# A change to a kernel

A Trainium2 kernel in Tile. Each change is traced through the code before it is run; then its result is given, and at the end why.

## The inputs

From the reference program:

~~~python
D_MODEL = 1024
BATCH = 1
SEQ = 2048
DEPTH = 1
DEC_BATCH = 1
DEC_SEQ = 256
PAST_LEN = 128
HEAD_DIM = 64
M_HEADS = 8
M_WIDTH = M_HEADS * HEAD_DIM
A_HEADS = 8
A_KV_HEADS = 2
A_WIDTH = A_HEADS * HEAD_DIM
KV_WIDTH = A_KV_HEADS * HEAD_DIM
MIX_WIDTH = M_WIDTH + A_WIDTH
N_GATES = 4 * M_HEADS
IN_COLS = 4 * M_WIDTH + N_GATES + A_WIDTH + 2 * KV_WIDTH
D_FF = 2816
CONV_W = 3
GRID_W = 64
CHUNK = 64
Q_BLOCK = 128
ROPE_THETA = 10000.0
EPS = 1e-6
kernel_name = "hybrid_mlstm_gqa_convffn_encoder"
_drawn_inputs = setup_inputs
def setup_inputs(seed: int = 0) -> dict:
    key = jax.random.key(seed)
    ks = jax.random.split(key, 20)
    nrm = jax.random.normal
    f32 = jnp.float32
    forget_bias = jnp.tile(jnp.linspace(3.0, 6.0, M_HEADS, dtype=f32), 2)
    b_gates = jnp.concatenate([
        0.1 * nrm(ks[0], (DEPTH, 2 * M_HEADS), f32),
        forget_bias[None] + 0.1 * nrm(ks[1], (DEPTH, 2 * M_HEADS), f32),
    ], axis=-1)
    conv_center = jnp.array([0.0, 1.0, 0.0], f32).reshape(1, 3, 1)
    return {
        "x_prompt": nrm(ks[2], (BATCH, SEQ, D_MODEL), f32),
        "x_sample": nrm(ks[3], (DEC_BATCH, DEC_SEQ, D_MODEL), f32),
        "w_in": nrm(ks[4], (DEPTH, D_MODEL, IN_COLS), f32) * D_MODEL ** -0.5,
        "b_gates": b_gates,
        "mh_norm_w": 1.0 + 0.05 * nrm(ks[5], (DEPTH, M_WIDTH), f32),
        "q_norm_w": 1.0 + 0.05 * nrm(ks[6], (DEPTH, HEAD_DIM), f32),
        "k_norm_w": 1.0 + 0.05 * nrm(ks[7], (DEPTH, HEAD_DIM), f32),
        "w_out": nrm(ks[8], (DEPTH, MIX_WIDTH, D_MODEL), f32) * MIX_WIDTH ** -0.5,
        "norm1_w": 1.0 + 0.05 * nrm(ks[9], (DEPTH, D_MODEL), f32),
        "norm2_w": 1.0 + 0.05 * nrm(ks[10], (DEPTH, D_MODEL), f32),
        "w_up": nrm(ks[11], (DEPTH, D_MODEL, 2 * D_FF), f32) * D_MODEL ** -0.5,
        "conv_w": conv_center + 0.3 * nrm(ks[12], (DEPTH, CONV_W, 2 * D_FF), f32),
        "conv_b": 0.01 * nrm(ks[13], (DEPTH, 2 * D_FF), f32),
        "w_down": nrm(ks[14], (DEPTH, D_FF, D_MODEL), f32) * D_FF ** -0.5,
        "final_norm_w": 1.0 + 0.05 * nrm(ks[15], (D_MODEL,), f32),
    }
def setup_inputs(seed=0):
    import zlib
    import numpy as np
    out = dict(_drawn_inputs(seed))
    spreads = {}
    factors = {'q_norm_w': 8.0, 'k_norm_w': 8.0, 'conv_b': 7.639, 'mh_norm_w': 3.215}
    for name, (base, spread) in spreads.items():
        noise = np.random.default_rng([zlib.crc32(name.encode()), seed]).standard_normal(out[name].shape)
        drawn = base * np.exp(spread * noise) if base else spread * noise
        out[name] = __import__('jax').numpy.asarray(drawn.astype(out[name].dtype))
    for name, factor in factors.items():
        out[name] = (out[name] * factor).astype(out[name].dtype)
    return out
~~~

## The kernel

This version passes the check below. Parts that the changes do not touch are left out, as marked.

~~~python
from contextlib import ExitStack, nullcontext
import numpy as np
import concourse.bass as bass
import concourse.tile as tile
from concourse import mybir
from concourse.masks import make_identity
F32 = mybir.dt.float32
F32R = mybir.dt.float32r
AF = mybir.ActivationFunctionType
ALU = mybir.AluOpType
AX = mybir.AxisListType
PSUM = bass.MemoryType.PSUM
DRAM = bass.MemoryType.DRAM
P = 128
D = 1024
NCC = D // P
T1, T2 = 2048, 256
T = T1 + T2
NT = T // P
NT1 = T1 // P
HD = 64
FF = 2816
NFC = FF // P
# ... lines 24 to 32 left out
BT = 256
NB = T // BT
# ... lines 35 to 48 left out
NP = NFC // 2
CG = 384
APRI = 1000
WB = 8
# ... lines 53 to 96 left out
def split(g, hi, lo, src, r, col=None):
    nc = g.nc
    nc.sync.dma_start(r, src)
    nc.scalar.activation(hi, r, AF.Copy, scale=1.0 if col is None else col)
    if col is None:
# ... lines 102 to 109 left out
def rstd_cols(g, sp, pp, sqs, n, ptag, name, bufs=1):
    nc = g.nc
    k = n // P
    ps = pp.tile([P, 512], F32, tag=ptag, name="rs_" + name, bufs=bufs)
    for t in range(k):
        for i, sq in enumerate(sqs):
            nc.tensor.matmul(ps[:, 504 + 2 * t:506 + 2 * t], sq[:, t * P:(t + 1) * P], g.ones, start=i == 0,
                             stop=i == len(sqs) - 1)
    r = sp.tile([P, 4], F32, tag="rcol", name="rcol_" + name)[:, 0:k]
    nc.vector.tensor_scalar(r, ps[:, 504:504 + 2 * k].rearrange("p (t o) -> p t o", o=2)[:, :, 0], EPS, None, ALU.add)
    nc.gpsimd.tensor_tensor(r, r, g.mhalf[:, 0:k], ALU.pow)
    return ps, r
# ... lines 122 to 125 left out
def rstd_bc(g, sp, pp, sqs, n, ptag, name, bufs=1):
    return rstd_rows(g, *rstd_cols(g, sp, pp, sqs, n, ptag, name, bufs), n)
def phase_a(g, tc, sw, st_x, after_x, after_mm, after_pj, wm):
    nc = g.nc
    with ExitStack() as st:
        sp = st.enter_context(tc.tile_pool(name="a_s", bufs=2, reuse_waits="tile"))
        cp = st.enter_context(tc.tile_pool(name="a_c", bufs=1, reuse_waits="tile"))
        pp = st.enter_context(tc.tile_pool(name="a_p", bufs=2, space=PSUM, reuse_waits="tile"))
# ... lines 134 to 139 left out
        pp.tile([P, 2, P], F32R, tag="pk", name="place_pk")
# ... lines 141 to 147 left out
        order = list(range(NT1, NT)) + list(range(NT1))
        first = [sw.tile([P, D], F32, tag="w", name=f"first{k}", bufs=WB) for k in range(8)]
        xw = [first[k].rearrange("p (c t) -> p c t", c=NCC) for k in range(NX0)]
        xs = {}
        def front_a(i):
            n = order.index(i)
# ... lines 154 to 163 left out
        def front_c(i):
            x = xs.pop(i)
# ... lines 166 to 171 left out
            ps = pp.tile([P, 2], F32, tag="rs", name=f"rs_a{i}", bufs=2)
# ... lines 173 to 176 left out
        def weights(cs):
            for c in cs:
                r = first[NX0 + c] if NX0 + c < 8 else sx.tile([P, D], F32, tag="x", name=f"ra{c}", bufs=3)
# ... lines 180 to 201 left out
        def mm(*tiles):
            pjs = [pj_.tile([P, 1024], F32, tag="pj", name=f"pj{i}", bufs=2) for i in tiles]
            cols = ((0, 512), (512, 800))
            if tiles[0] == order[0]:
# ... lines 206 to 212 left out
            for i in tiles:
                nTs.pop(i)
# ... lines 215 to 255 left out
        def gates(i0, n):
# ... lines 257 to 270 left out
            for i in range(i0, i0 + n):
# ... lines 272 to 276 left out
                pg = pp.tile([40, 2, P], F32, tag="pk", name=f"pg{i}")
# ... lines 278 to 280 left out
        def post2(i, kz):
            pk = pp.tile([P, 2, P], F32R, tag="pk", name=f"pk{i}")
# ... lines 283 to 287 left out
        front_a(order[0])
        front_b(order[0])
        weights(range(0, 3))
        front_a(order[1])
        front_c(order[0])
        weights(range(3, 6))
        front_b(order[1])
        front_a(order[2])
        weights(range(6, NCC))
        front_c(order[1])
        front_b(order[2])
        tables()
        front_c(order[2])
        tables2(slice(0, 2))
        front_a(order[3])
        prev = None
        steps = []
        for n, i in enumerate(order):
            pj, = mm(i)
            if n:
                post2(order[n - 1], prev)
# ... lines 309 to 312 left out
            with ExitStack() as behind:
                if n + 3 < NT:
                    behind.enter_context(tc.issue_after(front_b(order[n + 3]).ins))
                    front_c(order[n + 3])
# ... lines 317 to 319 left out
                prev = post_b(i, qk, r)
# ... lines 321 to 325 left out
                if wm:
                    wm.pop(0)()
            if n + 4 < NT:
                front_a(order[n + 4])
# ... lines 330 to 332 left out
            if n % 4 == 1:
                for _ in (steps.pop() if steps else ()):
# ... lines 335 to 337 left out
        for _ in steps[0]:
            pass
        post2(order[-1], prev)
def gate_math(g, tc):
# ... lines 342 to 349 left out
    with ExitStack() as st:
        sp = st.enter_context(tc.tile_pool(name="g_s", bufs=1, side="right", reuse_waits="tile"))
        pp = st.enter_context(tc.tile_pool(name="g_p", bufs=1, space=PSUM, side="right", reuse_waits="tile"))
# ... lines 353 to 361 left out
        end = (select("e_last", [[0, P]], -(P - 1), 1), select("e_first", [[0, P]], 0, -1))
# ... lines 363 to 365 left out
        pb = pp.tile([P, 2, NT, 8], F32, tag="pb", name="pb")
# ... lines 367 to 377 left out
        for i0 in range(0, NT, 6):
            pt = pp.tile([P, 6, 64], F32, tag="pt", name=f"gpt{i0}")
# ... lines 380 to 383 left out
        nm = sp.tile([P, 2, NT, 8], F32, name="nm")
        nc.vector.tensor_tensor(nm, b.rearrange("p n b h -> p b n h"), mt, ALU.subtract)
        pe = []
        for d in range(2):
            pe.append(pp.tile([P, 2, NT, 8], F32, tag="pb" if d else "pt", name=f"pe{d}"))
            for k, t in enumerate((mt, nm)):
                nc.tensor.matmul(pe[d][:, k].rearrange("p n h -> p (n h)"), end[d],
# ... lines 391 to 418 left out
        for i0 in range(0, NT, 4):
            n = min(4, NT - i0)
            pt = pp.tile([17, 4, P], F32, tag="pt", name=f"gnt{i0}")
# ... lines 422 to 426 left out
def attention(g, tc, s1, s2, pp):
    nc = g.nc
    sp = s1
# ... lines 430 to 440 left out
    def load_kv(grp, k0, k1, after=None):
# ... lines 442 to 444 left out
        sp = s2 if n == NT1 else s1
        kv[(grp, k0)] = parts = []
        for t0 in range(0, n, 4):
# ... lines 448 to 454 left out
            if after is not None:
# ... lines 456 to 482 left out
    def prep(n):
# ... lines 484 to 491 left out
        s.nm = "%d_%d" % s.qs[0][0:2]
        qz = qzs.pop(n)
        pq = pp.tile([P, 512], F32R, tag="sc", name="pq" + s.nm)
# ... lines 495 to 500 left out
        s.mx = sp.tile([P, 4, 4], F32, tag="mx", name="mx" + s.nm, bufs=2)
        s.nsp = -(-s.nk * P // 512)
        s.todo = [(t, z) for z in range(s.nsp) for t in range(s.nq)]
        return s
    def maxstep(s):
        t, z0 = s.todo.pop(0)
        w = min(512, s.nk * P - z0 * 512)
        ps = pp.tile([P, 512], F32, tag="sc", name=f"px{s.nm}_{t}_{z0}")
        nc.tensor.matmul(ps[:, 0:w], s.qq[:, t * P:(t + 1) * P], s.kv[z0][0][:, 0:w], start=True, stop=True)
        nc.vector.tensor_reduce(s.mx[:, t, z0:z0 + 1], ps[:, 0:w], AX.X, ALU.max)
    def prep2a(s):
        nq = s.nq
        s.m4 = sp.tile([P, 4], F32, tag="m4", name="m4" + s.nm, bufs=2)
        nc.vector.tensor_reduce(s.m4[:, 0:nq], s.mx[:, 0:nq, 0:s.nsp], AX.X, ALU.max)
        s.m4r = sp.tile([P, 4], F32R, tag="m4r", name="m4r" + s.nm, bufs=2)
        nc.vector.tensor_scalar(s.m4r[:, 0:nq], s.m4[:, 0:nq], -1.0, None, ALU.mult)
    def prep2b(s):
        pr = pp.tile([P, 512], F32, tag="sc", name="pr" + s.nm)
# ... lines 519 to 522 left out
    def scores(s, kp):
        N = s.N
        parts = []
        for z in range(2):
            ps = pp.tile([P, 512], F32, tag="sc", name=f"ps{s.nm}_{kp}_{z}")[:, 0:N]
# ... lines 528 to 538 left out
    def values(s, kp, parts):
        N = s.N
        if kp == 0:
            s.pv = pp.tile([P, 512], F32, tag="pv", name="pv" + s.nm, bufs=1)
        vs = [[v[:, (2 * kp + z) % 4, :] for v in s.kv[kp // 2][2]] for z in range(2)]
        todo = [(vs[z][k], parts[z][0]) for z in range(2) for k in range(2)] + [(vs[z][0], parts[z][1]) for z in range(2)]
        for k, (v, p) in enumerate(todo):
            nc.tensor.matmul(s.pv[0:HD if k in (1, 3) else P, 0:N], v, p, start=(kp == 0 and k == 0),
                             stop=(2 * kp + 2 == s.nk and k == 5))
    def fin1(s):
        N = s.N
        s.o1 = sp.tile([HD, 512], F32, tag="o1", name="o1" + s.nm, bufs=2)
        s.rs = sp.tile([HD, 512], F32, tag="rs", name="rs" + s.nm, bufs=1)
        nc.scalar.activation(s.o1[:, 0:N], s.pv[0:HD, 0:N], AF.Copy)
        nc.scalar.activation(s.rs[:, 0:N], s.pv[HD:P, 0:N], AF.Copy)
        s.left = list(range(0, N, P))
    def fin2(s):
        if s.left:
            r = s.rs[:, s.left[0]:s.left[0] + P]
            s.left.pop(0)
            nc.vector.reciprocal(r, r)
    def fin3(s):
        N = s.N
        nc.gpsimd.tensor_tensor(s.o1[:, 0:N], s.o1[:, 0:N], s.rs[:, 0:N], ALU.mult)
        for t0, (h, q0, q1) in part(s):
            r0 = HD * (h % 2)
            nc.gpsimd.dma_start(g.mix_d[q0 // 2:q1 // 2, r0:r0 + HD, 4 + h // 2].rearrange("n p t -> p n t"),
                                s.o1[:, t0 * P:(t0 + q1 - q0) * P].rearrange("p (n t) -> p n t", t=BT))
# ... lines 567 to 574 left out
    while cur.todo:
# ... lines 576 to 580 left out
    todo, fins = [], []
    def value():
        s, kp, parts = todo.pop(0)
        values(s, kp, parts)
        if kp == s.nk // 2 - 1:
            while fins:
                fins.pop(0)()
            fin1(s)
            fins.extend([lambda: fin2(s)] * 4 + [lambda: fin3(s), lambda: fin4(s)])
    for n in range(len(hbs)):
        nxt = prep(n + 1) if n + 1 < len(hbs) else None
# ... lines 592 to 594 left out
        for kp in range(nkp):
            todo.append((cur, kp, scores(cur, kp)))
# ... lines 597 to 600 left out
            if nxt is not None and nxt.todo:
                if n == len(hbs) // 2 - 1:
                    k = 2 * (kp - 2) - (nxt.nq * nxt.nsp - len(nxt.todo))
                else:
                    k = -(-len(nxt.todo) // max(nkp - kp - (MXZ if g.alone else MXE), 1))
                for i in range(k):
                    maxstep(nxt)
                    if i % 2:
                        yield 2 * A_MAX
                if not nxt.todo:
                    prep2a(nxt)
                    ready = nxt
            if len(todo) > PLAG:
                value()
                yield 0.6 * A_PAIR
            for _ in range(1 if kp < nkp - 1 else 2):
                if fins:
                    fins.pop(0)()
        if nxt is not None and nxt.todo:
            while nxt.todo:
                maxstep(nxt)
            prep2a(nxt)
            ready = nxt
# ... lines 624 to 626 left out
        cur = nxt
    while todo:
        yield A_PAIR
        value()
    while fins:
        fins.pop(0)()
def mlstm(g, tc, s1, sp, sw, sn, pj_, pm):
    nc = g.nc
    mhw = s1.tile([P, 4], F32, tag="mhw", name="mhw", bufs=1)
# ... lines 636 to 640 left out
    def weights(p):
# ... lines 642 to 651 left out
        for b in range(NB):
            s.kT.append(s1.tile([P, BT], F32, tag="kT", name=f"mkT{p}_{b}", bufs=NB))
            s.qb.append(s1.tile([P, 2, 2, P], F32, tag="qb", name=f"qb{p}_{b}", bufs=NB))
            s.va.append(s1.tile([P, 2, 2, 65], F32, tag="va", name=f"va{p}_{b}", bufs=NB))
# ... lines 656 to 661 left out
    def proj(s, b):
        nm = f"{s.p}_{b}"
# ... lines 664 to 666 left out
        pj = pj_.tile([P, 2, BT], F32, tag="mj", name="mj" + nm, bufs=MJ)
# ... lines 668 to 675 left out
        og = s1.tile([P, 2, P], F32, tag="og", name="og" + nm, bufs=1)
        pv = pj_.tile([P, 2, BT], F32, tag="mj", name="mv" + nm, bufs=MJ)
# ... lines 678 to 680 left out
        for o in range(2):
# ... lines 682 to 684 left out
            nc.scalar.activation(og[:, o], pv[:, o, P:BT], AF.Tanh, scale=g.rch[:, i:i + 1])
        nc.gpsimd.memset(s.va[b][:, :, :, 64:65], 1.0)
        nc.scalar.dma_start(g.og_d[s.p, b], og)
    def proj_halves(s, b, w0, name):
        nm = f"{s.p}_{b}"
# ... lines 690 to 692 left out
        pj = pj_.tile([P, 2, BT], F32, tag="mj", name=name + nm, bufs=MJ)
# ... lines 694 to 697 left out
    def proj_kv(s, b):
        pj = proj_halves(s, b, 0, "mj")
        nc.scalar.activation(s.kT[b], pj[:, 0], AF.Copy)
        s.vT = s1.tile([P, BT], F32, tag="og", name=f"vT{s.p}_{b}", bufs=1)
# ... lines 702 to 710 left out
    def proj_qo(s, b):
        og = s.og[b] = s1.tile([P, BT], F32, tag="ogT", name=f"ogT{s.p}_{b}", bufs=OTB)
# ... lines 713 to 723 left out
    def projT(s, b):
        nm = f"{s.p}_{b}"
# ... lines 726 to 728 left out
        kt = s1.tile([P, 2, P], F32, tag="kt", name="mkt" + nm, bufs=1)
        nc.scalar.activation(kt, pt, AF.Copy)
        for o in range(2):
            i = 2 * b + o
            kw = s.kw[i] = s1.tile([P, 2, 2, 64], F32, tag="kw", name=f"kw{s.p}_{i}", bufs=KWB)
# ... lines 734 to 736 left out
    def upd(s, i):
        nm = f"{s.p}_{i}"
        kw = s.kw.pop(i)
# ... lines 740 to 763 left out
    def out_m(s, i, o):
# ... lines 765 to 768 left out
        if s.p < LASTP:
            if i % 2 == 0:
                s.og = s1.tile([P, 2, P], F32, tag="ogT", name=f"ogr{s.p}_{i}", bufs=OTB)
# ... lines 772 to 778 left out
    def out_b(s, i, o):
        nm = f"{s.p}_{i}"
# ... lines 781 to 791 left out
        o.s1 = sp.tile([P, 2, 2, 65], F32, tag="s1", name="s1" + nm, bufs=S1B)
        nc.vector.tensor_tensor(o.s1, pI.rearrange("p h d e -> p d h e"),
                                tm[:, i, 2, :, s.hs].unsqueeze(3).to_broadcast([P, 2, 2, 65]), ALU.mult)
    def out_c(s, i, o):
        nm = f"{s.p}_{i}"
        s1 = o.s1
# ... lines 798 to 801 left out
        nc.vector.tensor_tensor(s1, pN, s1, ALU.add)
        dn = sp.tile([P, 2, 2], F32, tag="dn", name="dn" + nm, bufs=4)
        nc.vector.scalar_tensor_tensor(dn, s1[:, :, :, 64], -1.0, s1[:, :, :, 64], ALU.mult, ALU.max)
        nc.vector.tensor_tensor(dn, dn, tm[:, i, 3, :, s.hs], ALU.max)
        nc.vector.reciprocal(dn, dn)
        nc.vector.tensor_tensor(s1[:, :, :, 0:64], s1[:, :, :, 0:64],
                                dn.unsqueeze(3).to_broadcast([P, 2, 2, 64]), ALU.mult)
        hh = o.hh = sp.tile([P, 2, 64], F32, tag="hh", name="hh" + nm, bufs=DLAG)
        nc.vector.tensor_tensor(hh, s1[:, 0, :, 0:64], s1[:, 1, :, 0:64], ALU.add)
        ms = sp.tile([P, 2], F32, tag="mms", name="mms" + nm, bufs=4)
        for h in range(2):
            nc.scalar.activation(s1[:, 0, h, 0:64], hh[:, h, :], AF.Square, scale=0.125, accum_out=ms[:, h:h + 1])
# ... lines 814 to 820 left out
    def out_d(s, i, o):
        nm = f"{s.p}_{i}"
        pT = pm.tile([P, P], F32, tag="m", name="mT" + nm)
        nc.tensor.transpose(pT, o.hh.rearrange("p h d -> p (h d)"), g.ident)
        mx = sp.tile([P, P], F32, tag="mmx", name="mmx" + nm, bufs=2)
        if s.p < LASTP:
            nc.scalar.activation(mx, pT, AF.Copy, scale=mhw[:, s.p:s.p + 1])
        else:
            nc.vector.tensor_tensor(mx, pT, s.og[i // 2][:, (i % 2) * P:(i % 2) * P + P], ALU.mult)
        (nc.scalar if s.p < LASTP else nc.sync).dma_start(g.mix_d[i // 2, :, s.p, (i % 2) * P:(i % 2) * P + P], mx)
    def proj_steps(s):
        for b in range(NB + 2):
            if b < NB:
                (proj if s.p < LASTP else proj_kv)(s, b)
                if s.p == LASTP:
                    vback(s, b)
            if 2 <= b:
                with tc.high_priority(offset=MPRI):
                    upd(s, 2 * b - 4)
                    upd(s, 2 * b - 3)
            yield (6 if s.p < LASTP else 3) if b < NB else 0.5
            if 1 <= b <= NB:
                with tc.high_priority(offset=MPRI):
                    projT(s, b - 1)
            yield (6 if s.p < LASTP else 3) if b < NB else 0.5
    def out_steps(s):
        os_ = {}
        s.og = {}
        for i in range(NT + DLAG):
            if s.p == LASTP and i % 2 == 0 and i < NT:
                proj_qo(s, i // 2)
            if DLAG <= i:
                with tc.high_priority(offset=MPRI):
                    out_d(s, i - DLAG, os_.pop(i - DLAG))
            for lag, f in ((3, out_c), (2, out_b), (4, out_n), (1, out_a)):
                if lag <= i < NT + lag:
                    with tc.high_priority(offset=MPRI):
                        f(s, i - lag, os_[i - lag])
            if i == 0:
                os_[i] = out_l(s, i)
            if i + 1 < NT:
                with tc.issue_after(os_[i - DMB + 2].power) if i >= DMB - 2 else nullcontext():
                    os_[i + 1] = out_l(s, i + 1)
            if i < NT:
                with tc.issue_after(os_[i + 1].load.ins) if i + 1 < NT else nullcontext():
                    out_m(s, i, os_[i])
            yield (2.7 if s.p < LASTP else OW3) if i < NT else 1
    s = weights(0)
    yield from proj_steps(s)
    for p in range(4):
        with tc.high_priority(offset=MPRI):
            recur(s)
        outs = out_steps(s)
        if p < 3:
            s2 = weights(p + 1)
            ps = proj_steps(s2)
            for _ in range(4):
                yield next(outs)
            while True:
                a, b = next(outs, None), next(ps, None)
                if a is None and b is None:
                    break
                yield (a or 0) + (b or 0)
            s = s2
        else:
            yield from outs
def phase_c(g, sn, sp, pp, wps):
    nc = g.nc
    wo = ([], [])
    stage = []
    g.normed = set()
    def weights(k, c):
        w = wps[k].tile([P, 2, 512], F32R, tag="w", name=f"wo{c}_{k}", bufs=WB)
        wo[k].append(w)
        if k == 0:
            t = g.raw.tile([P, 512], F32, tag="raw", name=f"ro{c}_{k}", bufs=2)
        else:
            if c % 4 == 0:
                stage.append(sp.tile([P, 4, 512], F32, tag="x", name=f"ro{c}_{k}", bufs=2))
            t = stage[-1][:, c % 4]
# ... lines 901 to 907 stand in the diff
                if n and (n == 1 or n % 2 == 0):
                    m = sp.tile([P, 2, BT], F32R, tag="mx", name=f"cmx{b}_{c}", bufs=MXB)
                else:
                    m = sn.tile([P, 2, BT], F32R, tag="nT", name=f"cmx{b}_{c}", bufs=NTB)
                nc.sync.dma_start(f32(m[:, 1]), g.mix_d[b, :, c])
# ... lines 913 to 921 stand in the diff
            for c in range(NCC):
                for k, (a, h) in enumerate(((0, 0), (0, 1), (1, 0))):
                    nc.tensor.matmul(po[:, o], wo[z // 2][c][:, a, n], mx[c][:, h, :],
                                     start=(c == 0 and k == 0), stop=(c == NCC - 1 and k == 2))
                if c % 4 == 3:
                    yield
    def post(b, z, x, po, acc):
        xz = x[:, 2 * z:2 * z + 2]
        nc.vector.tensor_tensor(xz, po, xz, ALU.add)
        if z % 2:
            g.st.dma_start(g.x1_d[:, 2 * z - 2:2 * z + 2, b * BT:(b + 1) * BT], x[:, 2 * z - 2:2 * z + 2])
# ... lines 933 to 942 stand in the diff
            nc.vector.scalar_tensor_tensor(x[:, z], x[:, z], g.n2w[:, z:z + 1], r, ALU.mult, ALU.mult)
            if z % 4 == 3:
                if b * BT < N2A:
                    g.st.dma_start(g.n2_d[0][:, z - 3:z + 1, b * BT:(b + 1) * BT], x[:, z - 3:z + 1])
                if b * BT >= N2B:
                    g.st.dma_start(g.n2_d[1][:, z - 3:z + 1, b * BT - N2B:(b + 1) * BT - N2B], x[:, z - 3:z + 1])
        g.normed.add(b)
    for k in range(2):
        for c in range(NCC):
            weights(k, c)
# ... lines 953 to 983 stand in the diff
    return {k: pool.tile([P, NCC // 2, 2, NH], F32R, tag="n" + k, name=f"n{k}_{b}", bufs=1) for k in which}
def n2_load(g, ops, b, k, engs=("vector", "vector")):
    nc = g.nc
    n = (DT[b + 1] - DT[b]) // 2
    if k[0] == "t":
        i, h = SUMS[k]
        src = g.n2t_d[b, i, :, :, h]
    else:
        t = DT[b] - (0, N2B)[b] + n * (int(k[1]) - 1)
        src = g.n2_d[b][:, NCC // 2 * (int(k[0]) - 1):, t:t + n]
    for z in range(0, NCC // 2, 2):
        hi, lo = (ops[k][:, z:z + 2, a, 0:n] for a in range(2))
        nc.sync.dma_start(f32(lo), src[:, z:z + 2, 0:n])
        nc.scalar.activation(hi, f32(lo), AF.Copy)
        getattr(nc, engs[z // 2]).tensor_tensor(lo, f32(lo), f32(hi), ALU.subtract)
SUMS = {"t1": (0, 0), "t3": (0, 1), "t4": (1, 0), "t2": (1, 1)}
def n2_sums(g, pool, b, c, engs=("gpsimd",) * 4, tag="tc", bufs=3):
    nc = g.nc
    n = (DT[b + 1] - DT[b]) // 2
    m = n // 2
    for z in range(2):
        rs = []
        for k in range(2):
            r = pool.tile([P, NH], F32, tag=tag, name=f"rn{b}_{c}_{z}_{k}", bufs=bufs)[:, 0:n]
            r = r.rearrange("p (h t) -> p h t", h=2)
            src = g.n2_d[b][:, c + NCC // 2 * k, DT[b] - (0, N2B)[b]:DT[b + 1] - (0, N2B)[b]].rearrange("p (h t) -> p h t", h=2)
            nc.gpsimd.dma_start(r, src[:, :, z * m:z * m + m])
            rs.append(r)
        (b11, b12), (b21, b22) = ((r[:, 0], r[:, 1]) for r in rs)
        for eng, (o, p, q) in zip(engs, ((b11, b12, b11), (b12, b22, b12), (b22, b22, b11), (b21, b21, b22))):
            getattr(nc, eng).tensor_tensor(o, p, q, ALU.subtract)
        for k in range(2):
            nc.gpsimd.dma_start(g.n2t_d[b, k, :, c, :, z * m:z * m + m], rs[k])
def up_load(g, pools, b, jj):
    pool = pools[g.nup % 2]
    g.nup += 1
    rs = [pool.tile([P, D], F32, tag="raw", name=f"ru{b}_{jj + k}", bufs=2) for k in range(2)]
    for k, r in enumerate(rs):
        g.nc.sync.dma_start(r, g.w_up[jj + k].rearrange("p c n -> p (c n)"))
    return rs
# ... lines 1024 to 1030 stand in the diff
    nm = f"{b}_{jj}"
    r1, r2 = rs or up_load(g, s1, b, jj)
    h = D // 2
    a11, a12, a21, a22 = r1[:, 0:h], r1[:, h:D], r2[:, 0:h], r2[:, h:D]
    t1, t2, t4 = (s1[0].tile([P, h], F32, tag="tmp", name=f"tw{k}_{nm}", bufs=3) for k in (1, 2, 4))
    def mul(p, k, src, add=False):
        i = g.nwu = (g.nwu + 1) % WU
        w = s1[i // 3].tile([P, 2, NCC // 2, P], F32R, tag="wu", name=f"wu{k}_{nm}", bufs=3 if i < 3 else WU - 3)
        hi, lo = (w[:, a].rearrange("p c n -> p (c n)") for a in range(2))
        nc.scalar.activation(hi, src, AF.Copy)
        nc.vector.tensor_tensor(lo, src, f32(hi), ALU.subtract)
        for z in range(2):
            for c in range(NCC // 2):
                for i, (aa, bb) in enumerate(((0, 0), (0, 1), (1, 0))):
                    nc.tensor.matmul(p[:, z], w[:, aa, c, :], ops[k][:, c, bb, z * m:z * m + m],
                                     start=c == 0 and i == 0 and not add, stop=c == NCC // 2 - 1 and i == 2,
# ... lines 1047 to 1053 stand in the diff
    nc.gpsimd.tensor_tensor(t4, a12, t2, ALU.subtract)
    def rest(u1, u2):
        u11, u12, u21, u22 = (u[:, k * n:k * n + n].rearrange("p (z t) -> p z t", z=2) for u in (u1, u2) for k in range(2))
        def copy(o, p):
            nc.scalar.activation(o, p, AF.Copy)
        def add(o, p, q):
            nc.vector.tensor_tensor(o, p, q, ALU.add)
        copy(u11, p1)
        add(u11, p2, u11)
        mul(p1, "t2", t2, True)
        copy(u12, p1)
        p3 = bank("c" + nm)[:, :, 0:m]
        mul(p3, "t1", t1)
        copy(u21, p3)
        mul(p1, "t3", a21, True)
        add(u22, p1, u21)
        mul(p3, "22", t4, True)
        add(u12, p3, u12)
        mul(p1, "t4", a22, True)
        copy(u21, p1)
    return rest
DOPS = ("11", "21", "t4", "t2", "t3", "t1", "22")
def phase_u(g, tc, s1, pd, ops, first):
    nc = g.nc
    ND = T // BLK
    groups = [list(range(j, j + 2)) for j in range(0, NFC, 2)]
    with ExitStack() as st:
        sa = st.enter_context(tc.tile_pool(name="d_a", bufs=1, reuse_waits="tile"))
        for k in range(YB):
            sa.tile([P, BLK], F32, tag="y", name=f"place_y{k}", bufs=YB)
        for k in range(3):
            sa.tile([P, NH], F32, tag="tc", name=f"place_tc{k}", bufs=3)
        sp = st.enter_context(tc.tile_pool(name="d_s", bufs=2, reuse_waits="tile"))
        for k in range(2):
            sp.tile([P, D], F32, tag="raw", name=f"place_raw{k}", bufs=2)
        for k in range(WU - 3):
            sp.tile([P, 2, NCC // 2, P], F32R, tag="wu", name=f"place_wu{k}", bufs=WU - 3)
        for k in range(2):
            sp.tile([P, 2], F32, tag="yc", name=f"place_yc{k}", bufs=2)
        s1.append(sp)
        cp = st.enter_context(tc.tile_pool(name="d_c", bufs=1, reuse_waits="tile"))
        cw = cp.tile([P, 4, 2 * NFC], F32, name="cw")
        NC = NW - BLK
        carry = cp.tile([P, 2 * NFC, NC], F32, name="carry")
        sl = st.enter_context(tc.tile_pool(name="d_l", bufs=1, reuse_waits="tile"))
        late = n2_ops(sl, 0, ("t4", "22"))
        su = st.enter_context(tc.tile_pool(name="d_u", bufs=1, reuse_waits="tile"))
        for k in range(UB):
            su.tile([P, NW], F32, tag="u", name=f"place_u{k}", bufs=UB)
        sl2 = st.enter_context(tc.tile_pool(name="d_r", bufs=1, reuse_waits="tile"))
        late.update(n2_ops(sl2, 0, ("t3", "t1")))
        late = {k: late[k] for k in LATE}
        for k, e in zip(LATE, P0):
            n2_load(g, late, 0, k, engs=e)
        ops.update(late)
        nc.sync.dma_start(cw, g.conv)
        def bank(nm):
            return banks(g, pd[(g.nbank + 1) // 2 % 2], "p" + nm)
        for b in range(ND):
            nn = DT[b + 1] - DT[b]
            if b:
                ops = n2_ops(s1[0], b, EARLY)
                ops.update(n2_ops(sl, b, ("t4", "22")))
                ops.update(n2_ops(sl2, b, ("t3", "t1")))
                for k, e in zip(OPS, P1):
                    n2_load(g, ops, b, k, engs=e)
            def up(j):
                rest = first.pop(0) if first else up_start(g, s1, bank, ops, b, j)
                us = [su.tile([P, NW], F32, tag="u", name=f"u{b}_{j + k}", bufs=UB) for k in range(2)]
                o = NC if b else 1
                rest(*(u[:, o:o + nn] for u in us))
                return [conv(j + k, u) for k, u in enumerate(us)]
            def conv(jj, u):
                if b:
                    nc.scalar.activation(u[:, 0:NC], carry[:, jj, :], AF.Copy)
                if b < ND - 1:
                    nc.scalar.activation(carry[:, jj, :], u[:, BLK:NW], AF.Copy)
                y = sa.tile([P, BLK], F32, tag="y", name=f"y{b}_{jj}", bufs=YB)
                nc.scalar.activation(y, u[:, 1:1 + BLK], AF.Identity, scale=cw[:, 1, jj:jj + 1], bias=cw[:, 3, jj:jj + 1])
                cut = T1 - b * BLK
                if cut < BLK:
                    yc = sp.tile([P, 2], F32, tag="yc", name=f"yc{b}_{jj}", bufs=2)
                    nc.scalar.activation(yc, y[:, cut - 1:cut + 1], AF.Copy)
                for k, (s, e) in ((0, (0 if b else 1, BLK)), (2, (0, BLK if b < ND - 1 else BLK - 1))):
                    nc.vector.scalar_tensor_tensor(y[:, s:e], u[:, s + k:e + k], cw[:, k, jj:jj + 1], y[:, s:e],
                                                   ALU.mult, ALU.add)
                if cut < BLK:
                    for t, k in ((cut - 1, 0), (cut, 2)):
                        nc.scalar.activation(y[:, t:t + 1], u[:, t + k:t + k + 1], AF.Identity,
                                             scale=cw[:, k, jj:jj + 1], bias=yc[:, t - cut + 1:t - cut + 2])
# ... lines 1144 to 1146 left out
            for gi, gr in enumerate(groups):
                if b < ND - 1 and SG <= gi < SG + NCC // 2:
                    n2_sums(g, sa, b + 1, gi - SG)
                ygs = up(gr[0] + NFC)
# ... lines 1151 to 1166 left out
def phase_e(g, tc, pd):
# ... lines 1168 to 1170 left out
    with ExitStack() as st:
# ... lines 1172 to 1202 left out
        def sums(p, r):
# ... lines 1204 to 1257 left out
        def norm(hf, z, extra=()):
            ps = banks(g, pd[(g.nbank + 1) // 2 % 2], f"r{hf}_{z}")
# ... lines 1260 to 1279 left out
        def fetch_w(n):
            while wq and n > 0:
                k = wq.pop(0)
                ws[k] = weight(*k)
                n -= 1
        def fetch_t(n):
            while tq and n > 0:
                k = tq.pop(0)
# ... lines 1288 to 1291 left out
        todo = {}
        SZ = NP * G3
        def at(n, f):
            todo.setdefault(n, []).append(f)
# ... lines 1296 to 1299 left out
        for p in range(NP):
            if p + 1 < NP:
                at(4 * p, lambda p=p: load_sums(p + 1))
            at(4 * p + 1, lambda p=p: sums(p, sr4[p]))
# ... lines 1304 to 1319 left out
        for i, k in enumerate(DOPS):
            for z in range(G3):
                end = i == 6 and z == G3 - 1
                ps = [banks(g, pd[(g.nbank + 1) // 2 % 2], f"e{k}_{z}_{m}")[:, :, 0:CG] for m in range(2)]
# ... lines 1324 to 1329 left out
                def update(m):
                    def part(o, hf):
                        return C(o, hf)[:, 2 * m:2 * m + 2, z * CG:(z + 1) * CG]
                    for q, src in UPD[k]:
                        if src is None:
# ... lines 1335 to 1340 left out
                if end:
                    fetch_t(1)
                    qs = []
                    for m in range(2):
                        for p in range(NP):
                            mul(p, (2 * m, 2 * m + 1))
                            for f in todo.pop(n + p, ()) if m == 0 else ():
# ... lines 1348 to 1356 left out
                for p in range(NP):
# ... lines 1358 to 1362 left out
                    for f in todo.pop(n + p, ()):
# ... lines 1364 to 1366 left out
        assert not todo
def body(tc, aps, phases="abcd"):
# ... lines 1369 to 1373 left out
    with ExitStack() as st:
        dp = st.enter_context(tc.tile_pool(name="dram", bufs=1, space=DRAM))
        kp = st.enter_context(tc.tile_pool(name="konst", bufs=1))
        def pool(stack, name, **kw):
            return stack.enter_context(tc.tile_pool(name=name, reuse_waits="tile", **kw))
        def dram(name, shape):
            setattr(g, name, dp.tile(shape, F32, name=name))
        dram("n1_d", [NB, P, NCC, 2, 2, P])
        g.n2_d = [dp.tile([P, NCC, n], F32, name=f"n2_d{k}") for k, n in enumerate((N2A, T - N2B))]
        dram("n2t_d", [len(DT) - 1, 2, P, NCC // 2, 2, NH])
        dram("mix_d", [NB, P, NCC, BT])
        dram("x1_d", [P, NCC, T])
        g.a_d = [dp.tile([7, P, min(TG, NP - p), TW], F32, name=f"a_d{p}") for p in range(0, NP, TG)]
        g.s_d = [[dp.tile([P, D // 2], F32, name=f"s_d{k}_{p}") for p in range(NP)] for k in range(4)]
        dram("q_d", [NT, P, 8, P])
        dram("k_d", [2, P, T])
        dram("v_d", [2, 2, P, NT, HD])
        dram("nm_d", [NT, 17, P])
        dram("og_d", [4, NB, P, 2, P])
        g.ident = kp.tile([P, P], F32, name="ident")
        make_identity(nc, g.ident)
        g.identr = kp.tile([P, P], F32R, name="identr")
        nc.vector.tensor_copy(g.identr, g.ident)
        g.mhalf = kp.tile([P, 16], F32, name="mhalf")
        nc.gpsimd.memset(g.mhalf, -0.5)
        g.ones = kp.tile([P, 2], F32, name="ones")
        nc.gpsimd.memset(g.ones, 1.0)
        g.rc = kp.tile([P, NT], F32, name="rc")
        g.rch = kp.tile([P, NT], F32, name="rch")
        nw = kp.tile([P, 3, NCC], F32, name="nw")
        nc.sync.dma_start(nw, g.norms)
        g.n1w, g.n2w, g.fw = (nw[:, k] for k in range(3))
        s_wo = st.enter_context(ExitStack())
        with ExitStack() as s2:
            ab = pool(s2, "ab", bufs=1)
            g.tm = ab.tile([P, NT, 4, 2, 8], F32, name="tm")
            g.dec = ab.tile([P, 4, 2, NT], F32, name="dec")
            sw = pool(s_wo, "m_w", bufs=1, side="right")
            g.raw = pool(s_wo, "m_r", bufs=2, side="right")
            s_m = s2.enter_context(ExitStack())
            with ExitStack() as s3:
                rp = pool(s3, "rowp", bufs=1)
                g.rows = rp.tile([40, 2, T], F32, name="rows")
                g.gtm = rp.tile([P, NT, 2, 16], F32, name="gtm")
                def after_x():
                    g.sn = pool(s_wo, "m_n", bufs=1, side="right")
                def after_mm():
                    g.sm = pool(s_m, "m_s", bufs=2, side="right")
                def after_pj():
                    g.pj = pool(s_m, "m_j", bufs=MJ, space=PSUM, side="right")
                g.wm0 = []
                def wm(c):
                    w = sw.tile([P, 2, 512], F32R, tag="w", name=f"wm0_{c}", bufs=WB)
                    load_split(g, w[:, 0, :], w[:, 1, :], g.w_m[0, c], g.raw, f"rm0_{c}", RST, g.n1w[:, c:c + 1], bufs=2)
                    g.wm0.append(w)
                phase_a(g, tc, sw, s3.enter_context(ExitStack()), after_x, after_mm, after_pj,
                        [lambda c=c: wm(c) for c in range(NCC)])
                gate_math(g, tc)
            sm2 = pool(s_m, "m_o", bufs=2, side="right")
            pm = pool(s_m, "m_p", bufs=MB, space=PSUM, side="right")
            sk = pool(s2, "b_k", bufs=1)
            sa = pool(s2, "b_s", bufs=2)
            pa = pool(s2, "b_p", bufs=SCB, space=PSUM)
            def after_m():
                s_m.close()
                swo = pool(s_wo, "wo", bufs=1, side="right")
                sc = pool(s_wo, "c_s", bufs=2, side="right")
                pc = pool(s_wo, "c_p", bufs=2, space=PSUM, side="right")
                return phase_c(g, g.sn, sc, pc, (sw, swo))
            rest = run_both(g, tc, attention(g, tc, sa, sk, pa), mlstm(g, tc, g.sm, sm2, sw, g.sn, g.pj, pm), after_m)
        s5 = st.enter_context(ExitStack())
        pd = [pool(s5, "d_u", bufs=1, space=PSUM)]
        g.nbank = -1
        with ExitStack() as s2:
            s1 = pool(s2, "d_1", bufs=2)
            ops = n2_ops(s1, 0, EARLY)
            for tag, shape, n, dt in (("wu", [P, 2, NCC // 2, P], 3, F32R), ("tmp", [P, D // 2], 3, F32), ("raw", [P, D], 2, F32)):
                for k in range(n):
                    s1.tile(shape, dt, tag=tag, name=f"place_{tag}{k}_1", bufs=n)
            s1 = [s1]
# ... lines 1454 to 1466 stand in the diff
        phase_e(g, tc, pd)
        for n in list(aps):
            if n.startswith("dbg_"):
                nc.sync.dma_start(aps[n], getattr(g, n[4:])[:])
def run_both(g, tc, a, m, after_m):
    nm = (NT * 6 + 1) + 2 * (NT * 8.7 + 4) + (NT * 5.7 + 4) + NT * OW3
    g.mixed = set()
    g.alone = False
    da, dm = next(a), 0.0
    with ExitStack() as st:
        while dm is not None:
            if da is None or dm > nm - M_END or dm * g.a_total < LEAD * da * nm:
                s = next(m, None)
                dm = None if s is None else dm + s
            else:
                s = next(a, None)
                da = None if s is None else da + s
        c = after_m()
        g.alone = True
        st.enter_context(tc.manual_schedule(engines={mybir.EngineType.PE}))
        need, cost = next(c)
        have = 0.0
        pace = C_ALL / (g.a_total - da)
        while da is not None:
            while have >= cost and (need is None or need in g.mixed):
                have -= cost
                need, cost = next(c)
            with tc.high_priority(offset=APRI):
                s = next(a, None)
            da = None if s is None else da + s
            have = min(have + (s or 0) * pace, 2 * cost)
    return c
def rope_table():
    row = np.repeat(np.arange(T1 // 64, dtype=np.float32), 64)
    col = np.tile(np.arange(64, dtype=np.float32), T1 // 64)
    inv = (np.float32(10000.0) ** (-np.arange(16, dtype=np.float32) / np.float32(16))).astype(np.float32)
    ar, ac = row[:, None] * inv, col[:, None] * inv
    ang = np.concatenate([ar, ar, ac, ac], axis=-1)
    sgn = np.repeat(np.array([-1, 1, -1, 1], np.float32), 16)
    return np.ascontiguousarray(np.stack([np.cos(ang), np.sin(ang) * sgn], axis=1).astype(np.float32))
_OUTS = [("yT", (NCC, P, T))]
def layout(inputs):
    x = np.concatenate([inputs["x_prompt"][0], inputs["x_sample"][0]], axis=0)
    w_in = inputs["w_in"][0]
    def col(v):
        return v.reshape(-1, P).T
    w_m = w_in[:, :ACOL].reshape(NCC, P, 4, 4, P).transpose(3, 0, 1, 2, 4)
    w_m = np.concatenate([w_m[:LASTP], w_m[LASTP:][:, :, :, [1, 2, 0, 3]]], axis=0)
    arrays = {
        "xT": x.reshape(NT, P, NCC, P).transpose(0, 3, 2, 1),
        "w_a": np.concatenate([w_in[:, ACOL + 32:ACOL + 800], w_in[:, ACOL:ACOL + 32]], axis=1).reshape(NCC, P, 800),
        "w_m": w_m.reshape(4, NCC, P, 512),
        "w_up": inputs["w_up"][0].reshape(NCC, P, 2 * NFC, P).transpose(2, 1, 0, 3),
        "conv": np.stack([col(inputs["conv_w"][0, k]) for k in range(3)] + [col(inputs["conv_b"][0])], axis=1),
        "norms": np.stack([col(inputs[n].reshape(-1)) for n in ("norm1_w", "norm2_w", "final_norm_w")], axis=1),
        "mhw": col(inputs["mh_norm_w"][0].reshape(-1)),
        "rope": rope_table(),
    }
    for n in ("b_gates", "q_norm_w", "k_norm_w", "w_out", "w_down"):
        arrays[n] = inputs[n]
    return {n: np.ascontiguousarray(a) for n, a in arrays.items()}
def kernel(**inputs):
    import concourse.bacc as bacc
    from concourse.bass_utils import run_bass_kernel_spmd
    nc = bacc.Bacc("TRN2", target_bir_lowering=False, num_devices=1)
    arrays = layout(inputs)
    aps = {}
    for n, a in arrays.items():
        aps[n] = nc.dram_tensor(n, a.shape, mybir.dt.from_np(a.dtype), kind="ExternalInput").ap()
    for n, s in _OUTS:
        aps[n] = nc.dram_tensor(n, s, F32, kind="ExternalOutput").ap()
    with tile.TileContext(nc, schedule_with_timeline_sim=True) as tc:
        body(tc, aps, "agbcd")
    r = run_bass_kernel_spmd(nc, [arrays], core_ids=[0])
    y = np.ascontiguousarray(r.results[0]["yT"].reshape(D, T).T)
    return y[None, :T1], y[None, T1:]
~~~

## The check

Each version is built for the chip and then run in the instruction-level simulator with its race detector on. The run must end, and the outputs must be finite and agree with the reference within bounds. A version can fail by a data race, a semaphore race, a deadlock, NaN or inf, wrong values, a read of memory that it has not written, or a refusal by the build. The simulator fills memory that was never written with NaN and refuses most reads of bytes that still belong to an earlier tile. Tile gives a tile its slot at its first write; tiles of one tag take their slots in the order in which the code first writes them, while other ready work may be reordered; a deadlock over slots is found when the kernel is built.

## Change 1, to the kernel above

~~~diff
--- before.py
+++ after.py
@@ -901,7 +901,6 @@
         split(g, w[:, 0, :], w[:, 1, :], g.w_out[0, c * P:c * P + P, 512 * k:512 * k + 512], t)
     def loads(n, b):
         mx = []
-        x = sp.tile([P, NCC, BT], F32, tag="x", name=f"cx{b}", bufs=2)
         for z in range(4):
             for o in range(2):
                 c = 2 * z + o
@@ -913,9 +912,12 @@
                 nc.scalar.activation(m[:, 0], f32(m[:, 1]), AF.Copy)
                 nc.vector.tensor_tensor(m[:, 1], f32(m[:, 1]), f32(m[:, 0]), ALU.subtract)
                 mx.append(m)
+        return mx
+    def residual(b):
+        x = sp.tile([P, NCC, BT], F32, tag="x", name=f"cx{b}", bufs=2)
         for t in range(2):
             nc.sync.dma_start(x[:, :, t * P:(t + 1) * P], g.xT[2 * b + t])
-        return x, mx
+        return x
     def mm(b, z, mx, po):
         for o in range(2):
             n = slice(((2 * z + o) % 4) * P, ((2 * z + o) % 4 + 1) * P)
@@ -933,10 +935,13 @@
         q = acc if z == 0 else sp.tile([P, 2, BT], F32, tag="sq", name=f"csq{b}_{z}", bufs=1)
         nc.scalar.activation(q, xz, AF.Square, scale=1.0 / 32.0)
         if z:
-            nc.gpsimd.tensor_tensor(acc, acc, q, ALU.add)
+            (nc.vector if b == order[-1] and z == 3 else nc.gpsimd).tensor_tensor(acc, acc, q, ALU.add)
     def tail_a(b, x, acc):
-        nc.gpsimd.tensor_tensor(acc[:, 0], acc[:, 0], acc[:, 1], ALU.add)
-        return rstd_cols(g, sp, pp, [acc[:, 0]], BT, "r", f"c{b}")
+        return rstd_cols(g, sp, pp, acc, BT, "r", f"c{b}")
+    def fold(b, x, acc):
+        s = sp.tile([P, BT], F32, tag="fold", name=f"cfold{b}", bufs=1)
+        nc.gpsimd.tensor_tensor(s, acc[:, 0], acc[:, 1], ALU.add)
+        return b, x, [s]
     def tail_b(b, x, ps, r):
         r = rstd_rows(g, ps, r, BT)
         for z in range(NCC):
@@ -953,31 +958,39 @@
     sums = list(range(NCC // 2))
     order = (*range(NB - 2), NB - 1, NB - 2)
     nxt = loads(0, 0)
+    x = residual(0)
     yield None, C_LEAD
     prev = None
     for n, b in enumerate(order):
-        x, mx = nxt
+        mx = nxt
         for z in range(4):
             if z == 1 and n + 1 < NB:
                 yield 2 * order[n + 1], C_MM
                 nxt = loads(n + 1, order[n + 1])
             po = pp.tile([P, 2, BT], F32, tag="po", name=f"po{b}_{z}")
             for k, _ in enumerate(mm(b, z, mx, po)):
-                if z == 1 and k == 0 and prev is not None:
-                    tail_b(*prev)
+                if prev is not None and z == 1 and k == 1:
+                    prev = (*prev[0:2], *tail_a(*prev))
+                if z == 2 and k == 1:
+                    if prev is not None:
+                        tail_b(*prev)
+                    if n + 1 < NB:
+                        xn = residual(order[n + 1])
                 if z < 3 or k < 3:
                     yield None, C_MM
             if z == 0:
                 if prev is not None:
-                    prev = (*prev[0:2], *tail_a(*prev))
+                    prev = fold(*prev)
                 acc = sp.tile([P, 2, BT], F32, tag="acc", name=f"cacc{b}", bufs=1)
             post(b, z, x, po, acc)
             if (n, z) > (5, 0) and sums:
                 n2_sums(g, sp, 0, sums.pop(0), tag="rn", bufs=2)
         prev = (b, x, acc)
-    def end():
-        tail_b(*prev[0:2], *tail_a(*prev))
-    g.c_end = end
+        x = xn
+    def end_a():
+        b, x, acc = prev
+        g.c_rows = (b, x, *tail_a(b, x, [acc[:, 0], acc[:, 1]]))
+    g.c_end = (end_a, lambda: tail_b(*g.c_rows))
 OPS = ("11", "21", "t2", "t1", "t3", "22", "t4")
 EARLY, LATE = OPS[:3], OPS[3:]
 def n2_ops(pool, b, which):
@@ -1024,7 +1037,7 @@
 def banks(g, pool, name):
     k = g.nbank = g.nbank + 1
     return pool.tile([P, 2, 512], F32, tag=f"p{k % 2}", name=name, bufs=1)
-def up_start(g, s1, bank, ops, b, jj, rs=None):
+def up_start(g, s1, bank, ops, b, jj, rs=None, between=()):
     nc = g.nc
     n = (DT[b + 1] - DT[b]) // 2
     m = n // 2
@@ -1047,7 +1060,11 @@
                                      skip_group_check=add)
     p1, p2 = bank("a" + nm)[:, :, 0:m], bank("b" + nm)[:, :, 0:m]
     mul(p1, "11", a11)
+    for f in between[0:1]:
+        f()
     mul(p2, "21", a12)
+    for f in between[1:]:
+        f()
     nc.gpsimd.tensor_tensor(t1, a21, a22, ALU.add)
     nc.gpsimd.tensor_tensor(t2, t1, a11, ALU.subtract)
     nc.gpsimd.tensor_tensor(a21, a11, a21, ALU.subtract)
@@ -1454,13 +1471,14 @@
             g.nup, g.nwu = 0, -1
             rs = up_load(g, s1, 0, NFC)
             todo = [lambda k=k: n2_load(g, ops, 0, k) for k in EARLY]
-            for _ in rest:
-                if todo:
-                    todo.pop(0)()
-            for f in todo:
-                f()
-            first = [up_start(g, s1, lambda nm: banks(g, pd[(g.nbank + 1) // 2 % 2], "p" + nm), ops, 0, NFC, rs)]
-            g.c_end()
+            with tc.manual_schedule(engines={mybir.EngineType.PE}):
+                for _ in rest:
+                    if todo:
+                        todo.pop(0)()
+                for f in todo:
+                    f()
+                first = [up_start(g, s1, lambda nm: banks(g, pd[(g.nbank + 1) // 2 % 2], "p" + nm), ops, 0, NFC, rs,
+                                  g.c_end)]
             s_wo.close()
             pd.append(pool(s5, "d_v", bufs=1, space=PSUM))
             phase_u(g, tc, s1, pd, ops, first)
~~~

### Trace

1. Hunks in order.
- `loads`: the `cx{b}` tile (tag "x", bufs=2, pool `c_s`) and its two DMAs move to a new `residual(b)`.
- `post`: the last `acc` add (block `order[-1]`, z=3) moves from GpSimd to VectorE.
- `tail_a` takes a list of operands; new `fold` writes `s` (tag "fold", bufs=1, [P,256] fp32) on GpSimd.
- Main loop: `fold` at z=0, `tail_a` at z=1,k=1, `tail_b` and `residual(next)` at z=2,k=1; `x = xn`; `g.c_end` becomes a pair.
- `up_start`: `between` callbacks after the first and second `mul`.
- `body`: the rest of phase C and the first `up_start` sit inside `tc.manual_schedule(engines={PE})`.

2. Range of k. `mm` loops `o in range(2)`, `c in range(8)` and yields when `c % 4 == 3`, so k runs 0..3 per z. k=1 is reached once per z, after the o=0 group has received `stop` (c=7). The inserted `rstd_cols` matmuls fall between the two groups and target tag "r", not `po`. No accumulation group is cut.

3. Shape of `prev`. NB=9, order = (0,1,2,3,4,5,6,8,7).
- n=0: prev is None; x = `residual(0)`; z=2,k=1 gives xn = cx1; end: prev=(0,cx0,acc0), x=cx1.
- n=1, z=0: `fold` returns (0,cx0,[s]). z=1,k=1: `tail_a(0,cx0,[s])` gives (0,cx0,ps,r). z=2,k=1: `tail_b` takes four arguments, which match.
- n=7 (b=8): xn = `residual(order[8])` = cx7, reading `g.xT[14]`, `g.xT[15]`.
- n=8 (b=7): no `residual`; prev=(7,cx7,acc7) is bound before `x = xn`. `end_a` unpacks x from prev into its own local. Each block meets its own residual.

4. Do the two "x" slots suffice? First writes in order: `ro0_1`, `ro4_1` (weight staging), cx0, cx1, and on. cx0 needs the slot of `ro0_1`, freed by `split`, written earlier in the code. cx(n+1) needs the slot of cx(n-1), whose last readers are the `n2_d` stores in `tail_b`, and `tail_b(*prev)` stands directly above `xn = residual(...)`. Before the change `loads` at z=1 preceded `tail_b`; now the release precedes the request in code order. The slot wait always points backward.

5. "acc", bufs=1. cacc(b) is first written in `post` z=0 by `activation(q, ...)`. The last reader of the previous acc is `fold`, called just above the allocation. Release precedes request. For the last block the readers are the matmuls of `end_a`, and no later "acc" tile exists.

6. "fold", bufs=1. cfold of trip n is written at z=0 and read by `rstd_cols` at z=1 of the same trip; the next is written one trip later. `s` is fully written ([P,256]) and `rstd_cols` reads `sq[:, 0:128]` and `sq[:, 128:256]`. All operands are SBUF, legal for GpSimd; `s` is F32 as `acc[:, 0]` was. Growth is 256×4 = 1024 bytes per partition in `c_s`. The SBUF total cannot be formed from the printed lines.

7. `end_a` with two operands. Per t: matmul i=0 with `start`, i=1 with `stop`, into columns 504:506 then 506:508. The Trainium skill, "PSUM — Partial Sum Buffer", states that a first matmul clears the written-bits of the bank, not the data. Group t=0 completes before t=1 starts, so its sum stays in place. The result is the column sum of acc[:,0] plus that of acc[:,1], the same quantity up to rounding. Both halves are written at z=0 (`q = acc`). The VectorE add `tensor_tensor(acc, acc, q)` has two SBUF inputs starting at partition 0; Tile tracks acc and q across engines.

8. Can the fixed PE order close a cycle inside phase C? Under the manual order PE runs: po z=1 o=0, `rstd_cols`, z=1 o=1, z=2 o=0, `rstd_rows` (body left out), and on. `rstd_cols` needs `s` (GpSimd, from the previous block's posts) and the "r" slot, released by the previous `tail_b` multiplies on VectorE, a trip earlier. "po" has two slots; po z needs `post` z-2, earlier in code. The mx tiles of the next block are requested at z=1 as before; their slots depend on MXB and NTB, which are left out. The first part of phase C already ran under the manual PE schedule in `run_both`; the printed dependencies all point backward in code order.

9. Does `up_start` read something that only the later tail writes? The EARLY loads ("11","21","t2") are popped at yields of `rest`, reading `n2_d[0]` and `n2t_d[0]`. A read traced before its writer would see unwritten DRAM. `tail_b` now comes one z later (z=2,k=1 in place of z=1,k=0). `n2_sums(…, 0, …)` starts at (n,z)=(5,1) and runs at (5,1),(5,2),(5,3),(6,0). It reads `n2_d[0]` tokens DT[0]:DT[1]. At (5,1) the old code had finished `tail_b` of block 4 (tokens 1024..1279). The new code calls `tail_b` of block 4 at (5,2),k=1, after the `n2_sums` of (5,1). At that call only blocks 0..3, tokens 0..1023, are stored.

10. How far does DT[1] reach? DT, BLK, N2A are left out. The printed lines bound them: `ND = T // BLK`, `g.n2_d` has two entries indexed by b, and `(0, N2B)[b]` has two, so ND=2 and BLK=1152. For b=0 `conv` computes y over BLK columns from `u[:, 1:1+BLK]` and `u[:, s+2:e+2]`, with u written at offset 1 for nn = DT[1]-DT[0] columns. So nn is at least 1153, and DT[1] exceeds 1024 and lies in block 4. The old threshold `(n, z) > (5, 0)` agrees: it was the first point after `tail_b` of block 4. That condition line is context in the diff, unchanged.

11. The read itself. With nn ≈ 1154, n ≈ 577, m ≈ 288. `src` is split "(h t)" with h=2; z=1 reads `src[:, :, m:2m]`, for h=1 tokens about 865..1153. At (5,1), c=0, rows c=0 and c=4 of `n2_d[0]` for tokens 1024..1153 have no writer earlier in the trace. Tile builds dependencies from access history, so this DMA gets no wait on the later stores; instead the later stores wait behind it as write-after-read. The load therefore fetches never-written DRAM on every schedule, not racing data. The simulator fills it with NaN. From (5,2) on, `n2_sums` follows `tail_b` of block 4 and is sound.

12. Where the NaN goes. The subtractions carry it to `n2t_d[0, k, :, 0]`, then `n2_load` "t" operands, the up matmuls contracting over c=0, `conv`, and the output.

13. Remaining place: `end_a` and `tail_b` of block 7 inside `up_start` use tag "r" of `c_p`, closed only afterwards by `s_wo.close()`; block 7 stores to `n2_d[1]`, loaded in `phase_u` later. Nothing fails there.

14. Weighing. The certain fault is step 11, an ordered read of unwritten DRAM. The 1 KiB growth could refuse the build, but nothing printed shows it. The check describes unwritten memory as NaN-filled, so the forecast is NaN on the way; a report as an unwritten read is the next likeliest.

Verdict before the run: it produces NaN or inf (chance of passing: 10 in 100).

### Result

The version produced NaN or inf.

~~~text
NonfiniteError: n2_d0_61 has 17408 nan elements, 23.448275862068964%
~~~

## Trying a fix

Steps 9 to 12 found this. In `n2_d0_61`, 17408 elements are 128 partitions times 136 tokens; 23.448 per cent makes the read 128 × 580, so m = 290 and `DT[1]` = 1160. Tokens 1024 to 1159 are block 4's, which `tail_b` stores only at (5, 2).

~~~diff
--- before.py
+++ after.py
@@ -984,6 +984,7 @@
                 acc = sp.tile([P, 2, BT], F32, tag="acc", name=f"cacc{b}", bufs=1)
             post(b, z, x, po, acc)
-            if (n, z) > (5, 0) and sums:
-                n2_sums(g, sp, 0, sums.pop(0), tag="rn", bufs=2)
+            if (n, z) > (5, 1) and sums:
+                for _ in range(2 if (n, z) == (5, 2) else 1):
+                    n2_sums(g, sp, 0, sums.pop(0), tag="rn", bufs=2)
         prev = (b, x, acc)
         x = xn
~~~

The first sums now follow the `post` of (5, 2), after `tail_b` of block 4 at k = 1, so every token below 1160 has a writer. Two sums there, then one each at (5, 3) and (6, 0), finish all four where they finished before, so the "t2" load keeps its place behind them. The failing version built, and the patch adds no tile. The two "rn" slots turn over as before. What remains is a race or wrong value that the NaN hid. Chance of passing: 85 in 100.

The patched version passed the check.

The run confirms that starting the sums at (5, 2) cures the fault, and that all four can still end at (6, 0); the patched version was not run on a chip. It gives up only the head start of the first sum, whose loads no longer stand ahead of block 4's stores. That the "t2" load stays behind the sums rests on left-out pacing constants and on the passing run. No other place to mend shows.

## Why change 1 failed

The rule comes from the code: `n2_sums` may be traced only after every `tail_b` that stores the tokens it loads. Tile draws dependencies from earlier accesses, so a load traced before its store does not wait for it.

Before the change, `tail_b(*prev)` at z=1, k=0 stood ahead of the first sum of the same z, and that order alone protected the load.

A chip would be harmed too: it would load stale DRAM bytes for those tokens into the `n2t_d` sums.

The trace in hindsight. Steps 9 to 11 decided it, by the right cause. Step 11's guessed extents fall short: "nn ≈ 1154, n ≈ 577, m ≈ 288" are 1160, 580, 290; "865..1153" is 870..1159; "tokens 1024..1153" is 1024..1159. Step 10's bound of 1153, derived with DT left out, holds. Step 12's path to the output was not run, since the check stopped at `n2_d0`. Steps 8 and 13 rested on left-out MXB, NTB, N2A and N2B. Step 9 raised the `EARLY` loads and never closed them; the patched version ends the sums where the kernel before the change did, and passes. The result settles space and slots: the build accepted the kernel, and the patched version keeps the 1024-byte "fold" tile. Unwritten DRAM was reported as NaN.

To carry over. When a change moves a store to a DRAM scratch tensor later in a traced loop, recheck every unchanged loop-position condition, such as `(n, z) > (5, 0)`, that releases a reader of that tensor. Count the token range stored at that point against the range loaded, then repeat for the readers of that reader's output.
